# Mixture-of-experts entry norm taken from the transposed rows, with ScalarE split look-ahead, bank placement and the last trip of the GpSimd item loop rearranged

A Trainium2 kernel in raw Bass, reviewed for correctness before it was run.

## The reference

~~~python
import math
import jax, jax.numpy as jnp
from jax import lax
import numpy as np
D_MODEL = 1024
BATCH = 1
SEQ = 256
DEPTH = 2
N_MIXERS = 2
DIFF_HEAD_DIM = 64
DIFF_HEADS = D_MODEL // (2 * DIFF_HEAD_DIM)
MOBA_HEAD_DIM = 64
MOBA_HEADS = D_MODEL // MOBA_HEAD_DIM
MOBA_BLOCK = 256
MOBA_TOPK = 3
Q_BLOCK = 128
MOBA_Q_CHUNK = 16
D_FF = 2816
N_EXPERTS = 8
TOP_K_EXPERTS = 2
D_EXPERT = 3584
NORM_EPS = 1e-6
SUBLN_EPS = 1e-5
N_DIFF_LAYERS = (DEPTH + 1) // 2
N_MOBA_LAYERS = DEPTH // 2
kernel_name = 'hybrid_diffattn_moba_moe_trunk'
def alibi_slopes(n_heads):
    return jnp.asarray(2.0 ** (-8.0 * np.arange(1, n_heads + 1) / n_heads), dtype=jnp.float32)
def rms_norm(x, g, eps=NORM_EPS):
    x32 = x.astype(jnp.float32)
    y = x32 * lax.rsqrt(jnp.mean(x32 * x32, axis=-1, keepdims=True) + eps)
    return (y * g.astype(jnp.float32)).astype(x.dtype)
def swiglu(u, w_gate, w_up, w_down):
    return (jax.nn.silu(u @ w_gate) * (u @ w_up)) @ w_down
def diff_attention(h, w_qkv, w_o, lam, subln, layer_idx):
    B, S, _ = h.shape
    H, d = DIFF_HEADS, DIFF_HEAD_DIM
    q, k, v = jnp.split(h @ w_qkv, 3, axis=-1)
    q = q.reshape(B, S, H, 2, d).transpose(0, 2, 3, 1, 4)
    k = k.reshape(B, S, H, 2, d).transpose(0, 2, 3, 1, 4)
    v = v.reshape(B, S, H, 2 * d).transpose(0, 2, 1, 3)
    lam_init = 0.8 - 0.6 * math.exp(-0.3 * layer_idx)
    l32 = lam.astype(jnp.float32)
    lam_full = jnp.exp(jnp.sum(l32[0] * l32[1])) - jnp.exp(jnp.sum(l32[2] * l32[3])) + lam_init
    slopes = alibi_slopes(H)
    key_pos = jnp.arange(S)
    scale = d ** -0.5
    def query_block(start):
        qb = lax.dynamic_slice_in_dim(q, start, Q_BLOCK, axis=3)
        s = jnp.einsum('bhiqd,bhikd->bhiqk', qb, k).astype(jnp.float32) * scale
        dist = (start + jnp.arange(Q_BLOCK))[:, None] - key_pos[None, :]
        bias = -slopes[:, None, None] * dist.astype(jnp.float32)
        s = jnp.where(dist >= 0, s + bias[None, :, None], -jnp.inf)
        p = jax.nn.softmax(s, axis=-1)
        a = p[:, :, 0] - lam_full * p[:, :, 1]
        return jnp.einsum('bhqk,bhkd->bhqd', a.astype(v.dtype), v)
    o = lax.map(query_block, jnp.arange(0, S, Q_BLOCK))
    o = o.transpose(1, 0, 3, 2, 4).reshape(B, S, H, 2 * d)
    o = rms_norm(o, subln, SUBLN_EPS) * (1.0 - lam_init)
    return o.reshape(B, S, H * 2 * d) @ w_o
def moba_attention(h, w_qkv, w_o):
    B, S, _ = h.shape
    H, d, BLK = MOBA_HEADS, MOBA_HEAD_DIM, MOBA_BLOCK
    q, k, v = jnp.split(h @ w_qkv, 3, axis=-1)
    q = q.reshape(B, S, H, d).transpose(0, 2, 1, 3)
    k = k.reshape(B, S, H, d).transpose(0, 2, 1, 3)
    v = v.reshape(B, S, H, d).transpose(0, 2, 1, 3)
    NB = -(-S // BLK)
    pad = NB * BLK - S
    k_blocks = jnp.pad(k, ((0, 0), (0, 0), (0, pad), (0, 0))).reshape(B, H, NB, BLK, d)
    v_blocks = jnp.pad(v, ((0, 0), (0, 0), (0, pad), (0, 0))).reshape(B, H, NB, BLK, d)
    k_mean = jnp.mean(k_blocks, axis=3)
    k_eff = min(MOBA_TOPK, NB)
    b_idx = jnp.arange(B)[:, None, None, None]
    h_idx = jnp.arange(H)[None, :, None, None]
    slopes = alibi_slopes(H)
    scale = d ** -0.5
    def query_chunk(start):
        qc = lax.dynamic_slice_in_dim(q, start, MOBA_Q_CHUNK, axis=2)
        t = start + jnp.arange(MOBA_Q_CHUNK)
        own = start // BLK
        gate = jnp.einsum('bhqd,bhnd->bhqn', qc, k_mean).astype(jnp.float32)
        gate = jnp.where(jnp.arange(NB) < own, gate, -jnp.inf)
        _, sel = lax.top_k(gate, k_eff)
        valid = jnp.arange(k_eff) < own
        k_sel = k_blocks[b_idx, h_idx, sel]
        v_sel = v_blocks[b_idx, h_idx, sel]
        s_sel = jnp.einsum('bhqd,bhqjsd->bhqjs', qc, k_sel).astype(jnp.float32) * scale
        pos_sel = sel[..., None] * BLK + jnp.arange(BLK)
        dist_sel = (t[:, None, None] - pos_sel).astype(jnp.float32)
        s_sel = jnp.where(valid[:, None], s_sel - slopes[None, :, None, None, None] * dist_sel, -jnp.inf)
        k_own = lax.dynamic_index_in_dim(k_blocks, own, axis=2, keepdims=False)
        v_own = lax.dynamic_index_in_dim(v_blocks, own, axis=2, keepdims=False)
        s_own = jnp.einsum('bhqd,bhsd->bhqs', qc, k_own).astype(jnp.float32) * scale
        dist_own = t[:, None] - (own * BLK + jnp.arange(BLK))[None, :]
        s_own = jnp.where(dist_own >= 0,
                          s_own - slopes[None, :, None, None] * dist_own.astype(jnp.float32),
                          -jnp.inf)
        scores = jnp.concatenate([s_sel.reshape(B, H, MOBA_Q_CHUNK, k_eff * BLK), s_own], axis=-1)
        p = jax.nn.softmax(scores, axis=-1).astype(v.dtype)
        p_sel = p[..., :k_eff * BLK].reshape(B, H, MOBA_Q_CHUNK, k_eff, BLK)
        p_own = p[..., k_eff * BLK:]
        return (jnp.einsum('bhqjs,bhqjsd->bhqd', p_sel, v_sel)
                + jnp.einsum('bhqs,bhsd->bhqd', p_own, v_own))
    o = lax.map(query_chunk, jnp.arange(0, S, MOBA_Q_CHUNK))
    o = o.transpose(1, 0, 3, 2, 4).reshape(B, S, H * d)
    return o @ w_o
def moe_swiglu(h, router, w_gate, w_up, w_down):
    B, S, D = h.shape
    tok = h.reshape(B * S, D)
    logits = (tok @ router).astype(jnp.float32)
    top_v, top_i = lax.top_k(logits, TOP_K_EXPERTS)
    w = jax.nn.softmax(top_v, axis=-1)
    gates = jnp.sum(jax.nn.one_hot(top_i, N_EXPERTS, dtype=jnp.float32) * w[..., None], axis=1)
    out = jnp.zeros_like(tok)
    for e in range(N_EXPERTS):
        out = out + gates[:, e:e + 1].astype(tok.dtype) * swiglu(tok, w_gate[e], w_up[e], w_down[e])
    return out.reshape(B, S, D)
def setup_inputs(seed: int = 0) -> dict:
    key = jax.random.key(seed)
    ks = jax.random.split(key, 18)
    D = D_MODEL
    nrm = jax.random.normal
    return {
        'x': nrm(ks[0], (BATCH, SEQ, D), jnp.float32),
        'norm_mix': 1.0 + 0.02 * nrm(ks[1], (DEPTH, D), jnp.float32),
        'norm_ffn': 1.0 + 0.02 * nrm(ks[2], (DEPTH, D), jnp.float32),
        'diff_w_qkv': nrm(ks[3], (N_DIFF_LAYERS, D, 3 * D), jnp.float32) * D ** -0.5,
        'diff_w_o': nrm(ks[4], (N_DIFF_LAYERS, D, D), jnp.float32) * D ** -0.5,
        'diff_lambda': 0.1 * nrm(ks[5], (N_DIFF_LAYERS, 4, DIFF_HEAD_DIM), jnp.float32),
        'diff_subln': 1.0 + 0.02 * nrm(ks[6], (N_DIFF_LAYERS, 2 * DIFF_HEAD_DIM), jnp.float32),
        'moba_w_qkv': nrm(ks[7], (N_MOBA_LAYERS, D, 3 * D), jnp.float32) * D ** -0.5,
        'moba_w_o': nrm(ks[8], (N_MOBA_LAYERS, D, D), jnp.float32) * D ** -0.5,
        'ffn_w_gate': nrm(ks[9], (N_DIFF_LAYERS, D, D_FF), jnp.float32) * D ** -0.5,
        'ffn_w_up': nrm(ks[10], (N_DIFF_LAYERS, D, D_FF), jnp.float32) * D ** -0.5,
        'ffn_w_down': nrm(ks[11], (N_DIFF_LAYERS, D_FF, D), jnp.float32) * D_FF ** -0.5,
        'moe_router': nrm(ks[12], (N_MOBA_LAYERS, D, N_EXPERTS), jnp.float32) * D ** -0.5,
        'moe_w_gate': nrm(ks[13], (N_MOBA_LAYERS, N_EXPERTS, D, D_EXPERT), jnp.float32) * D ** -0.5,
        'moe_w_up': nrm(ks[14], (N_MOBA_LAYERS, N_EXPERTS, D, D_EXPERT), jnp.float32) * D ** -0.5,
        'moe_w_down': nrm(ks[15], (N_MOBA_LAYERS, N_EXPERTS, D_EXPERT, D), jnp.float32) * D_EXPERT ** -0.5,
        'final_norm': 1.0 + 0.02 * nrm(ks[16], (D,), jnp.float32),
    }
def reference(x, norm_mix, norm_ffn, diff_w_qkv, diff_w_o, diff_lambda, diff_subln,
              moba_w_qkv, moba_w_o, ffn_w_gate, ffn_w_up, ffn_w_down,
              moe_router, moe_w_gate, moe_w_up, moe_w_down, final_norm):
    h = x
    for i in range(DEPTH):
        j = i // N_MIXERS
        u = rms_norm(h, norm_mix[i])
        if i % N_MIXERS == 0:
            mix = diff_attention(u, diff_w_qkv[j], diff_w_o[j], diff_lambda[j], diff_subln[j], i)
        else:
            mix = moba_attention(u, moba_w_qkv[j], moba_w_o[j])
        h = h + mix
        u = rms_norm(h, norm_ffn[i])
        if i % 2 == 0:
            ffn = swiglu(u, ffn_w_gate[j], ffn_w_up[j], ffn_w_down[j])
        else:
            ffn = moe_swiglu(u, moe_router[j], moe_w_gate[j], moe_w_up[j], moe_w_down[j])
        h = h + ffn
    return rms_norm(h, final_norm)
_drawn_inputs = setup_inputs
def setup_inputs(seed=0):
    import zlib
    import numpy as np
    out = dict(_drawn_inputs(seed))
    spreads = {}
    factors = {}
    for name, (base, spread) in spreads.items():
        noise = np.random.default_rng([zlib.crc32(name.encode()), seed]).standard_normal(out[name].shape)
        drawn = base * np.exp(spread * noise) if base else spread * noise
        out[name] = __import__('jax').numpy.asarray(drawn.astype(out[name].dtype))
    for name, factor in factors.items():
        out[name] = (out[name] * factor).astype(out[name].dtype)
    return out
~~~

## The kernel before

This version passed the check below.

Parts that the change does not touch are left out, as marked.

~~~python
import math
from contextlib import ExitStack
import numpy as np
import concourse.bass as bass
from concourse import mybir
F32 = mybir.dt.float32
F32R = mybir.dt.float32r
I32 = mybir.dt.int32
U32 = mybir.dt.uint32
ALU = mybir.AluOpType
ACT = mybir.ActivationFunctionType
AX = mybir.AxisListType
P = 128
GROUP = 512
RING = 7
HL = 12
AHEAD = 8
LO_AHEAD = 6
GS = 8
SLOT = GS * GROUP
BIG = 1e30
def trunk(nc, x, norm_mix, norm_ffn, diff_w_qkv, diff_w_o, diff_lambda, diff_subln, moba_w_qkv, moba_w_o,
          ffn_w_gate, ffn_w_up, ffn_w_down, moe_router, moe_w_gate, moe_w_up, moe_w_down, final_norm, out):
    _, T, D = x.shape
    TB = T // P
    KD = D // P
    FF = ffn_w_gate.shape[2]
    E, DE = moe_w_gate.shape[1], moe_w_gate.shape[3]
    W = 512
    NF = -(-FF // W)
    NE = DE // W
    FBW = W // P
    PAIRS = D // P
    UNITS = PAIRS * TB
    EPS, SUB_EPS, SUB = 1e-6, 1e-5, 1.0 - (0.8 - 0.6 * math.exp(0.0))
    LAM_INIT = 0.8 - 0.6 * math.exp(0.0)
    SCALE = 64 ** -0.5
# ... lines 38 to 45 left out
    QKV = [("qk", 0), ("v", 0), ("qk", 1), ("qk", 2), ("v", 1), ("qk", 3)]
# ... lines 47 to 69 left out
    NS = len(slots)
# ... lines 71 to 73 left out
    NG = first_group[NS]
    STEPS = UNITS + 2
    FIRST_WO = 12
    FILL = [[3] * 8 + [2] * 4 + [2, 2, 1, 1, 2, 3], [3] * 8 + [2] * 4 + [2, 2, 1, 1, 2, 2]]
    TURN_AT = {9: 0, 11: 1}
# ... lines 79 to 98 left out
    IS = len(item_slots)
    IG = GS * IS
    MAX_ITEMS = E + 3
    LAST_TURN = GS * item_slot["down", NE - 2] + 4
    LAST_GATHER = GS * item_slot["down", NE - 1] + 2
    assert IS % RING == 0 and IG % HL == 0 and all(g == GS for _, g in slots[-RING:])
    assert NG % 4 == 0 and all(g % 4 == 0 for _, g in slots)
    with ExitStack() as ctx:
        def sb(name, shape, dt=F32, stack=ctx):
            return stack.enter_context(nc.sbuf_tensor(name, shape, dt))
        def sem(name):
            return ctx.enter_context(nc.semaphore(name))
# ... lines 111 to 209 left out
        psA = ctx.enter_context(nc.psum_tensor("psA", [P, 2, W], F32))
        psB = ctx.enter_context(nc.psum_tensor("psB", [P, 2, W], F32))
        psY = ctx.enter_context(nc.psum_tensor("psY", [P, 4, W], F32))
        x_rows = nc.dram_tensor("x_rows", [T + 1, D], F32, kind="Internal").ap()
        out_rows_of = nc.dram_tensor("out_rows_of", [(MAX_ITEMS + 1) * P, D], F32, kind="Internal").ap()
        table_of = nc.dram_tensor("table_of", [(MAX_ITEMS + 2) * P, 3], F32, kind="Internal").ap()
# ... lines 216 to 324 left out
        def hid_parts(c):
            if c % 2 == 0:
                return hhi, hlo
            return [t[:, :, :].rearrange("p (b a) n -> p b (a n)", a=2) for t in (ihi, ilo)]
        def blocks(t, first, n):
            return t[:, first:first + n, :].rearrange("p k t -> p (k t)")
        def T_part(which, first, n):
# ... lines 332 to 371 left out
        ATTN = [1, 4]
        TURNS = {0: 0, 1: 4, 4: 8}
        GAIN_ROW = (0, 2 * KD, KD, 3 * KD)
        NORM_OF = {0: 0, 2: 1, 3: 2}
        ADDED = {2: 0, 3: 4}
        PARTS = [(half, tb) for half in range(2) for tb in range(TB)]
# ... lines 378 to 381 left out
        def raw_block(b, q):
            return psY[:, q, :] if b == 0 else blocks(resT, 2 * q, 2)
        def four(ps):
            return ps[:, :, :].rearrange("p b (a t) -> p (b a) t", t=T)
        def row_bank(half, tb):
            return psY[:, tb, :] if half == 0 else (psY[:, 2, :], psB[:, 1, :])[tb]
        sq_first, sq_next = blocks(hidT, 0, 2), blocks(hidT, 2, 2)
        raw_sq = (sq_first, sq_next, rowbuf[:, 1, 0:W], rowbuf[:, 1, W:D])
        SUMMED = 4 * 3 + 3
        def slot_bank(q):
            return psY[:, 2 + q, :]
        def first_bank(q):
            return psA[:, 1, :] if q == 0 else slot_bank(q)
        @block.sync
        def _(sp):
            for tb in range(TB):
                sp.dma_start(rowbuf[:, tb, :], x[0, tb * P:(tb + 1) * P, :]).then_inc(x_in[tb], 16)
            for s, (src, groups) in enumerate(slots):
                if s == 2:
                    sp.dma_start(lam, diff_lambda[0].partition_broadcast(P)).then_inc(lam_in, 16)
# ... lines 402 to 405 left out
                if s in paired:
                    dst = dst.rearrange("p (k a n) -> p k a n", a=2, n=T)
                    first = 0
                    if s == 0:
                        for j in range(3):
                            ks = slice(2 * j, 2 * j + 2)
                            for a in range(2):
                                sp.dma_start(dst[:, ks, a, :], src[:, ks, a, :]).then_inc(head_in[j], 16)
                        first = 6
                    for a in range(2):
                        sp.dma_start(dst[:, first:, a, :], src[:, first:, a, :]).then_inc(slot_full[s % RING], 16)
                else:
                    dst = dst.rearrange("p (k n) -> p k n", n=src.shape[2])
                    sp.dma_start(dst, src).then_inc(slot_full[s % RING], 16)
            used_past = sp.alloc_register("used_past")
            sp.reg_mov(used_past, NG + GS * (1 - RING))
            def load(r, dst, src):
                sp.wait_ge(group_used, used_past)
                sp.dma_start(dst, src).then_inc(slot_full[r], 16)
                sp.reg_add(used_past, used_past, GS)
            def item(i, e):
# ... lines 427 to 453 left out
        def _(act):
# ... lines 455 to 468 left out
            def squares(b, q):
# ... lines 470 to 473 left out
                if q >= 2 and b:
                    act.wait_ge(sq_added, 4 * NORM_OF[b] + q - 1)
                part = raw_sq[q if b == 0 else min(q, 1)]
                nc.scalar.activation(part, blocks(resT, 2 * q, 2), ACT.Square, scale=D ** -0.5).then_inc(sq_done, 1)
            def normed_hi(b, q):
                if b == 0:
# ... lines 480 to 506 left out
            def copy_probT(layer, u):
# ... lines 508 to 510 left out
                if u >= 2:
                    act.wait_ge(pv_done, n - 1)
                nc.scalar.copy(probsT[:, u % 2, 0:blocks, :], psY[:, 2, 0:blocks * P]).then_inc(probT_out, 1)
            def head_square(u):
                pair, tb = u // TB, u % TB
# ... lines 516 to 519 left out
                nc.scalar.activation(junk[:, :], rowbuf[:, tb, pair * P:(pair + 1) * P], ACT.Square,
                                     accum_out=head_ssq[:, pair // 2, at:at + 1]).then_inc(o_ssq, 1)
            def split_qk(layer, j):
                n = 2 * (4 * layer + j)
                if j >= 2:
                    act.wait_ge(score_done, UNITS * layer + 4 * (j - 1))
                for a, (dst, src) in enumerate(((q_hi, q_raw), (k_hi, k_raw))):
                    act.wait_ge(qk_raw, n + a + 1)
                    nc.scalar.copy(dst[j % 2][:, :, :], src[j % 2][:, :, :]).then_inc(qk_hi, 1)
            def copy_values(layer, idx):
                half = QKV[idx][1]
                act.wait_ge(norm_set, 2 * layer + 1)
                act.wait_ge(group_used, first_group[first_slot["qkv", layer] + idx + 1])
                ps = psA if idx % 2 == 0 else psB
# ... lines 534 to 546 left out
            for q in range(KD // 2):
                act.wait_ge(xlo_done, q + 1)
                nc.scalar.copy(blocks(resT, 2 * q, 2), psY[:, q, :]).then_inc(resT_set, 1)
            for layer in range(2):
                s0 = first_slot["qkv", layer]
# ... lines 552 to 557 left out
                if layer == 0:
                    act.wait_ge(lam_dot, 1)
                    nc.scalar.activation(small[:, 2:4], small[:, 0:2], ACT.Exp).then_inc(lam_exp, 1)
                split_qk(layer, 0)
                for t in range(STEPS):
# ... lines 563 to 588 left out
                    if t == UNITS:
                        heads_hi(ATTN[layer], 2, 3)
                end = first_group[first_slot["wo", layer] + 2]
                split_to(end)
                heads_hi(ATTN[layer], 3, 4)
                if layer == 1:
                    break
                split_to(end - 2 + AHEAD)
                for q in range(2):
                    normed_hi(2, q)
                split_to(end + AHEAD)
                for q in range(2, 4):
                    normed_hi(2, q)
# ... lines 602 to 604 left out
                for c in range(NF):
                    w = width[c]
                    split_to(first_group[gate_slot[c] + 1] + AHEAD + (0 if c else 4))
                    act.wait_ge(gate_done, c + 1)
                    nc.scalar.activation(flat(hidT, w), flat(hidT, w), ACT.Silu).then_inc(silu_done, 1)
                    last = down_slot[c - 1] if 0 < c < NF - 1 else up_slot[c]
                    split_to(first_group[last + 1] + AHEAD)
# ... lines 612 to 626 left out
            nc.scalar.copy(count[:, 1, :], before[:, :]).then_inc(count_set, 1)
            def item_split(i, first, last):
                for m in range(first, last, 2):
                    j, g = m // GS, m % GS
# ... lines 631 to 634 left out
            def gather_hi(i, q, bank):
                act.wait_ge(gather_mm, 2 * i + (q + 1))
                for a in range(4):
                    col = GAIN_ROW[3] + 4 * q + a
                    ins = nc.scalar.activation(ihi[:, 4 * q + a, :], bank[:, a * P:(a + 1) * P], ACT.Copy,
                                               scale=gain_cols[:, col:col + 1])
                ins.then_inc(ihi_done, 1)
            def hidden_hi(i, c):
                act.wait_ge(m_hidT, i * NE + (c + 1))
                nc.scalar.copy(hhi[:, :, place_of(c)], psB[:, 1, :].rearrange("p (b t) -> p b t", t=P)).then_inc(m_hhi, 1)
            def raw_hi(first, n):
                nc.scalar.copy(T_part(0, first, n), blocks(resT, first, n)).then_inc(thi_done, n)
            def raw_square(q):
                nc.scalar.activation(raw_sq[q], blocks(resT, 2 * q, 2), ACT.Square, scale=D ** -0.5).then_inc(sq_done, 1)
            split_to(NG)
            item_split(0, 0, AHEAD - 2)
            for q in range(2):
                act.wait_ge(block_added, 2 * q + 2)
                raw_hi(2 * q, 2)
            raw_square(0)
            act.wait_ge(block_added, 6)
            raw_hi(4, 2)
            raw_square(1)
            raw_square(2)
            for k in range(6, KD):
                act.wait_ge(block_added, k + 1)
                raw_hi(k, 1)
            raw_square(3)
            act.wait_ge(logit_mm, 1)
            nc.scalar.copy(logitT[:, :], psA[0:2 * E, 0, 0:T]).then_inc(logitT_out, 1)
            act.wait_ge(rowT_mm, TB)
            act.wait_ge(sq_added, SUMMED - 1)
            nc.scalar.copy(rowbuf[:, :, 0:W], psY[:, 0:TB, :]).then_inc(rows_set, 1)
            nc.scalar.activation(small[:, 8:9], ones[:, 0:1], ACT.Silu)
            act.wait_ge(pos_mm, 2)
            nc.scalar.copy(pos[:, TB, :], psB[:, 0, 0:E]).then_inc(pos_set, 1)
            act.wait_ge(first_set, 1)
            nc.scalar.copy(pos[:, 0:TB, :], psA[:, 0, 0:TB * E].rearrange("p (b e) -> p b e", e=E)).then_inc(pos_set, 1)
            item_split(0, AHEAD - 2, AHEAD)
            act.wait_ge(zero_set, 1)
            act.dma_start(out_rows_of[E * P:(MAX_ITEMS + 1) * P, :].rearrange("(b p) n -> p b n", p=P),
# ... lines 676 to 679 left out
            with act.Fori(0, n) as i:
                item_split(i, AHEAD, AHEAD + 2)
                act.wait_ge(gate_set, i + 1)
                act.wait_ge(y_stored, 16 * (i + 1))
                act.wait_ge(group_used, used_at(i, 0))
                nc.scalar.activation(out_row(0), psY[:, 0:2, :].rearrange("p b n -> p (b n)"), ACT.Copy,
                                     scale=gate_of_slot[:, 0:1]).then_inc(y_out, 1)
                done = AHEAD + 2
                for c in range(NE):
                    stop = GS * (item_slot["gate", c] + 1) + AHEAD
                    item_split(i, done, stop)
                    done = stop
                    if c:
                        hidden_hi(i, c - 1)
                    if c == 0:
                        act.wait_ge(rs_set, i + 1)
                    act.wait_ge(group_used, used_at(i, stop - AHEAD))
                    nc.scalar.activation(hid, psA[:, 0, :], ACT.Silu, scale=rs_of_slot[:, 0:1]).then_inc(m_silu, 1)
                stop = LAST_TURN + AHEAD
                item_split(i, done, stop)
                hidden_hi(i, NE - 1)
                gather_hi(i + 1, 0, slot_bank(0))
                item_split(i, stop, IG)
                item_split(i + 1, 0, AHEAD // 2)
                gather_hi(i + 1, 1, slot_bank(1))
                item_split(i + 1, AHEAD // 2, AHEAD)
            act.wait_ge(gate_set, n + 1)
            for half in range(2):
                act.wait_ge(group_used, used_at(n, 4 * half - 4))
                nc.scalar.activation(yhi[:, half * W:(half + 1) * W], psY[:, half, :], ACT.Copy,
                                     scale=gate_of_slot[:, 0:1]).then_inc(yhi_done, 1)
            act.dma_start(gain, final_norm.partition_broadcast(P)).then_inc(gain_in, 16)
            for part, (half, tb) in enumerate(PARTS):
                act.wait_ge(add_done, part + 1)
                cs = slice(half * W, (half + 1) * W)
                nc.scalar.activation(out_row(tb)[:, cs], rowbuf[:, tb, cs], ACT.Square, scale=D ** -0.5,
                                     accum_out=ssq[:, half, tb:tb + 1]).then_inc(ssq_done, 1)
            act.wait_ge(rstd_done, 1)
            for tb in range(TB):
                act.wait_ge(out_gained, tb + 1)
                part = out_row(tb)[:, 0:W]
                nc.scalar.activation(part, part, ACT.Copy, scale=rstd[:, 1, tb:tb + 1]).then_inc(out_first, 1)
        @block.gpsimd
        def _(pool):
# ... lines 724 to 753 left out
            nc.gpsimd.tensor_tensor(q_scale[:, 1, :], q_scale[:, 1, :], repeat(second_head[:, 0], 1, PAIRS),
                                    ALU.mult).then_inc(scales_set, 1)
            def root(norm, at):
                pool.wait_ge(norm_eps, norm + 1)
                nc.gpsimd.tensor_tensor(at, at, halfneg[:, 0:TB], ALU.pow).then_inc(norm_set, 1)
            root(0, rstd_all[:, T:T + TB])
            for q in range(4):
                pool.wait_ge(o_ssq, (q + 1) * UNITS // 4)
                at = head_rstd[:, q, :]
                link(nc.gpsimd.tensor_scalar(at, head_ssq[:, q, :], 1.0 / P, SUB_EPS, ALU.mult, ALU.add))
                nc.gpsimd.tensor_tensor(at, at, halfneg[:, 0:2 * TB], ALU.pow).then_inc(o_rstd, 1)
            for norm in range(1, 3):
                root(norm, rstd_all[:, T:T + TB])
# ... lines 767 to 782 left out
            nc.gpsimd.memset(over4[:, 0:4], 0.0)
            nc.gpsimd.tensor_scalar(first_place[:, :], expert_no[:, :], float(P), None, ALU.mult)
            nc.gpsimd.tensor_scalar(jump_base[:, :], expert_no[:, :], -float(P), float(P * (E - 1)), ALU.mult,
                                    ALU.add).then_inc(scales_set, 1)
            tt = nc.gpsimd.tensor_tensor
            tt(sum_parts[:, :], ident[0:2 * E, 0:E], ident[0:2 * E, E:2 * E], ALU.add).then_inc(scales_set, 1)
            pool.wait_ge(sq_done, 4 * 3 + 2)
            tt(raw_sq[0], raw_sq[0], raw_sq[1], ALU.add).then_inc(sq_added, 1)
            root(3, rstd[:, 0, :])
            pool.wait_ge(pos_set, 1)
            link(nc.gpsimd.tensor_scalar(over[:, 5:5 + E], pos[:, 2, :], float(P), None, ALU.is_gt))
            link(tt(over2[:, 2:2 + E], over[:, 4:4 + E], over[:, 3:3 + E], ALU.add))
            link(tt(over4[:, 4:4 + E], over2[:, 2:2 + E], over2[:, 0:E], ALU.add))
            link(tt(over_before[:, :], over4[:, 4:4 + E], over4[:, 0:E], ALU.add))
            link(tt(extra_f[:, 0:1], over_before[:, E - 1:E], over[:, 4 + E:5 + E], ALU.add))
            nc.gpsimd.tensor_copy(extra[:, 0:1], extra_f[:, 0:1]).then_inc(table_set, 1)
            pool.wait_ge(rows_set, 1)
            pool.wait_ge(rows_next, 1)
            for tb in range(TB):
                pool.dma_start(x_rows[tb * P:(tb + 1) * P, :], rowbuf[:, tb, :]).then_inc(scratch_set, 16)
            for s in range(3):
                ins = nc.gpsimd.tensor_scalar(hit[:, s, :], over_before[:, :], float(s), None, ALU.is_equal)
            link(ins)
            link(tt(hit[:, :, :], hit[:, :, :], repeat(over[:, 5:5 + E], 1, 3), ALU.mult))
            link(tt(hit[:, :, :], hit[:, :, :], repeat(expert_no[:, :], 1, 3), ALU.mult))
            for w in (4, 2):
                link(tt(hit[:, :, 0:w], hit[:, :, 0:w], hit[:, :, w:2 * w], ALU.add))
            link(tt(extra_f[:, 1:4], hit[:, :, 0], hit[:, :, 1], ALU.add))
            nc.gpsimd.tensor_copy(extra[:, 1:4], extra_f[:, 1:4]).then_inc(table_set, 1)
            link(nc.gpsimd.tensor_scalar(jump[:, :], over_before[:, :], float(P), None, ALU.mult))
            link(tt(jump[:, :], jump[:, :], jump_base[:, :], ALU.add))
            pool.wait_ge(pos_set, 2)
            link(nc.gpsimd.tensor_scalar(far[:, :, :], pos[:, 0:TB, :], float(P), None, ALU.is_ge))
# ... lines 816 to 826 left out
            link(tt(wtmp[:, 0, :], wtmp[:, 0, :], rstd[:, 0, :], ALU.mult))
            link(tt(wtmp[:, 0, :], euler[:, :], wtmp[:, 0, :], ALU.pow))
            link(nc.gpsimd.tensor_scalar(wtmp[:, 1, :], wtmp[:, 0, :], 1.0, None, ALU.add))
            link(tt(pairs[:, 0, :, 1], wtmp[:, 1, :], minus_one[:, :], ALU.pow))
            tt(pairs[:, 1, :, 1], pairs[:, 0, :, 1], wtmp[:, 0, :], ALU.mult).then_inc(pairs_set, 1)
            pool.wait_ge(pairs_set, 1)
            pool.wait_ge(scratch_set, 16 * 4)
            for a in range(2):
                for tb in range(TB):
                    nc.gpsimd.indirect_dma_start(table_of[:, :], bass.IndirectOffsetOnAxis(row_of[:, a, tb:tb + 1], 0),
                                                 pairs[:, a, tb, :], None).then_inc(pairs_out, 16)
            pool.wait_ge(pairs_out, 16 * 4)
            pool.dma_start(table[:, :, :], table_of.rearrange("(b p) c -> p b c", p=P)).then_inc(table_in, 16)
            pool.wait_ge(table_in, 16)
            n = n_items(pool)
            with pool.Fori(0, n) as i:
                pool.wait_ge(y_out, i + 1)
                nc.gpsimd.tensor_copy(gate_of_slot[:, :], table[:, bass.ds(i + 1, 1), 1]).then_inc(gate_set, 1)
                pool.wait_ge(gather_mm, 2 * i + 2)
                nc.gpsimd.tensor_copy(token_of[:, :], table[:, bass.ds(i + 2, 1), 0]).then_inc(token_set, 1)
                pool.wait_ge(table_in, 16)
                pool.wait_ge(token_set, i + 1)
                nc.gpsimd.indirect_dma_start(slot_rows[:, :], None, x_rows[:, :],
                                             bass.IndirectOffsetOnAxis(token_of[:, 0:1], 0)).then_inc(slot_rows_in, 16)
                pool.wait_ge(m_hid, i * NE + NE)
                nc.gpsimd.tensor_copy(rs_of_slot[:, :], table[:, bass.ds(i + 2, 1), 2]).then_inc(rs_set, 1)
            nc.gpsimd.tensor_copy(last_token[:, 0:1], table[:, bass.ds(n, 1), 0])
            link(nc.gpsimd.tensor_copy(last_token[:, 1:2], table[:, bass.ds(n, 1), 0]))
            pool.wait_ge(y_stored, 16 * (n + 1))
            link(tt(last_token[:, 1:2], last_token[:, 1:2], minus_block[:, :], ALU.add))
            for tb in range(TB):
                nc.gpsimd.tensor_scalar(pickT[:, tb * P:(tb + 1) * P], slotno[:, :], last_token[:, tb:tb + 1], None,
                                        ALU.is_equal).then_inc(pickT_set, 1)
            for a in range(2):
                if a:
                    pool.wait_ge(back_in, 16 * TB)
                for tb in range(TB):
                    nc.gpsimd.indirect_dma_start(rowbuf[:, tb, :], None, out_rows_of[:, :],
                                                 bass.IndirectOffsetOnAxis(row_of[:, a, tb:tb + 1], 0),
                                                 compute_op=ALU.add).then_inc(back_in, 16)
            at = rstd[:, 1, :]
            pool.wait_ge(ssq_done, 2)
            link(nc.gpsimd.tensor_scalar(at, ssq[:, 0, :], EPS, None, ALU.add))
            pool.wait_ge(ssq_done, 4)
            link(tt(at, at, ssq[:, 1, :], ALU.add))
            tt(at, at, halfneg[:, 0:TB], ALU.pow).then_inc(rstd_done, 1)
        @block.vector
        def _(dve):
# ... lines 875 to 908 left out
            def add_block(bank, q, signal, n=1):
                r = blocks(resT, 2 * q, 2)
                nc.vector.tensor_tensor(r, bank, r, ALU.add).then_inc(signal, n)
            def add_squares(norm, q, part):
                dve.wait_ge(sq_done, 4 * norm + q + 1)
                if q >= 2:
                    dve.wait_ge(sq_added, 4 * norm + q - 1)
                nc.vector.tensor_tensor(sq_first, sq_first, part, ALU.add).then_inc(sq_added, 1)
            def sum_squares(norm):
                for q in range(1, KD // 2):
                    add_squares(norm, q, sq_next if norm else raw_sq[q])
                dve.wait_ge(sq_added, 4 * norm + 3)
                nc.vector.tensor_tensor(sq_next[:, 0:T], sq_first[:, 0:T], sq_first[:, T:2 * T], ALU.add).then_inc(sq_added, 1)
            def norm_column(norm):
                dve.wait_ge(norm_mm, norm + 1)
                if norm < 3:
                    dst, src = rstd_all[:, T:T + TB], psY[:, 3, T:T + TB]
                else:
                    dst, src = rstd[:, 0, :], psY[:, 3, 0:TB * 64].rearrange("p (b n) -> p b n", n=64)[:, :, 0]
                nc.vector.tensor_scalar(dst, src, EPS, None, ALU.add).then_inc(norm_eps, 1)
            def norm_diagonals(norm):
                dve.wait_ge(norm_set, norm + 1)
                for tb in range(TB):
                    ins = nc.vector.tensor_scalar(hidT[:, 3, tb * P:(tb + 1) * P], ident[:, :],
                                                  rstd_all[:, T + tb:T + tb + 1], None, ALU.mult)
                ins.then_inc(norm_diag, 1)
            def norm_spread(norm):
                dve.wait_ge(spread_mm, norm + 1)
                link(nc.vector.tensor_copy(rstd_all[:, 0:T], psY[:, 3, 0:T]))
            def copy_qk(layer, idx):
                j = QKV[idx][1]
# ... lines 940 to 949 left out
                nc.vector.tensor_tensor(k_raw[j % 2][:, :, :], ps[:, 1, :].rearrange("p (a t) -> p a t", t=T),
                                        repeat(rstd_all[:, 0:T], 1, 2), ALU.mult).then_inc(qk_raw, 1)
            def halve_qk(layer, idx):
                j = QKV[idx][1]
# ... lines 954 to 959 left out
            def minima(layer, u):
# ... lines 961 to 964 left out
                for i in range(2):
                    s = psY[:, i, 0:keys]
                    nc.vector.tensor_tensor_reduce(
                        out=s, in0=s, in1=d, scale=slopes[layer][2 * (u // TB) + i], scalar=3e38, op0=ALU.add,
                        op1=ALU.min, accum_out=score_min[:, layer, u, i:i + 1]).then_inc(min_done, 1)
            def combine(u):
                keys = (u % TB + 1) * P
# ... lines 972 to 1139 left out
            dve.wait_ge(block_done, 2)
            add_block(psB[:, 0, :], 2, block_added, 2)
            for q in range(2):
                raw_lo(2 * q, 2)
            dve.wait_ge(group_used, NG)
            for a in range(2):
                r = resT[:, 6 + a, :]
                nc.vector.tensor_tensor(r, psB[:, 1, a * T:(a + 1) * T], r, ALU.add).then_inc(block_added, 1)
            raw_lo(4, 2)
            for a in range(2):
                raw_lo(6 + a, 1)
            dve.wait_ge(sq_done, 4 * 3 + 4)
            dve.wait_ge(sq_added, SUMMED - 2)
            nc.vector.tensor_tensor(raw_sq[1], raw_sq[2], raw_sq[3], ALU.add).then_inc(sq_added, 1)
            dve.wait_ge(sq_added, SUMMED - 1)
            nc.vector.tensor_tensor(raw_sq[0], raw_sq[0], raw_sq[1], ALU.add).then_inc(sq_added, 1)
            dve.wait_ge(logit_mm, 2)
            for tb in range(TB):
                ins = nc.vector.max(top[:, tb, :], psA[:, 1, tb * E:(tb + 1) * E])
            link(ins)
            for tb in range(TB):
                ins = nc.vector.max_index(top_at[:, tb, :], top[:, tb, :], psA[:, 1, tb * E:(tb + 1) * E])
            link(ins)
            link(nc.vector.tensor_copy(top_atf[:, :, :], top_at[:, :, :]))
            link(nc.vector.tensor_tensor(chosen[:, :, :, :], repeat(repeat(expert_no[:, :], 1, TB), 1, 2),
                                         repeat(top_atf[:, :, 0:2].rearrange("p b a -> p a b"), 3, E), ALU.is_equal))
            nc.vector.tensor_tensor(member[:, :, :], chosen[:, 0, :, :], chosen[:, 1, :, :], ALU.add).then_inc(member_set, 1)
            norm_column(3)
            dve.wait_ge(member_set, 1)
            dve.wait_ge(pos_mm, 1)
            nc.vector.scalar_tensor_tensor(
                out=first[:, :], in0=psA[:, 0, 0:TB * E].rearrange("p (b e) -> p b e", e=E)[:, :, 0], scalar=1.0,
                in1=f(member[:, :, 0]), op0=ALU.add, op1=ALU.mult).then_inc(first_set, 1)
            dve.wait_ge(first_set, 1)
            for tb in range(TB):
                nc.vector.tensor_scalar(pick[:, tb, :], slotno[:, :], first[:, tb:tb + 1], -1.0, ALU.subtract,
                                        ALU.is_equal).then_inc(pick_set, 1)
            dve.wait_ge(sq_added, SUMMED)
            for tb in range(TB):
                dve.wait_ge(rowT_mm, TB + tb + 1)
                ins = nc.vector.tensor_copy(rowbuf[:, tb, W:D], row_bank(1, tb))
            ins.then_inc(rows_next, 1)
            def gather_lo(i, q, bank):
                dve.wait_ge(ihi_done, 2 * i + (q + 1))
                for a in range(4):
                    k, col = 4 * q + a, GAIN_ROW[3] + 4 * q + a
                    nc.vector.scalar_tensor_tensor(
                        out=ilo[:, k, :], in0=bank[:, a * P:(a + 1) * P], scalar=gain_cols[:, col:col + 1],
                        in1=f(ihi[:, k, :]), op0=ALU.mult, op1=ALU.subtract).then_inc(ilo_done, 1)
            def hidden_lo(i, c):
                dve.wait_ge(m_hhi, i * NE + (c + 1))
                nc.vector.tensor_tensor(hlo[:, :, place_of(c)], psB[:, 1, :].rearrange("p (b t) -> p b t", t=P),
                                        f(hhi[:, :, place_of(c)]), ALU.subtract).then_inc(m_hlo, 1)
            dve.wait_ge(norm_mm, 5)
            nc.vector.tensor_copy(rs_of_slot[:, :], psB[:, 0, T:T + 1]).then_inc(rs_set, 1)
            gather_lo(0, 0, first_bank(0))
            n = n_items(dve)
            with dve.Fori(0, n) as i:
                gather_lo(i, 1, slot_bank(1))
                item_halve(i, AHEAD - 2, AHEAD, 2)
                done = AHEAD
                for c in range(NE):
                    stop = GS * (item_slot["gate", c] + 1) + AHEAD
                    item_halve(i, done, stop, 4 if c else 2)
                    if c:
                        hidden_lo(i, c - 1)
                    done, stop = stop, GS * (item_slot["up", c] + 1) + AHEAD
                    item_halve(i, done, stop)
                    done = stop
                    dve.wait_ge(m_silu, i * NE + (c + 1))
                    if c == 0:
                        dve.wait_ge(rs_set, i + 1)
                    dve.wait_ge(group_used, used_at(i, stop - AHEAD))
                    nc.vector.scalar_tensor_tensor(out=hid, in0=psB[:, 0, :], scalar=rs_of_slot[:, 0:1], in1=hid,
# ... lines 1214 to 1241 left out
        def _(pe):
# ... lines 1243 to 1247 left out
            def turn_heads(b, first, last):
                for q in range(first, last):
# ... lines 1250 to 1262 left out
                    ins.then_inc(turn_done, 1)
            def sum_norm(norm):
                pe.wait_ge(sq_added, 4 * norm + 4)
                if norm == 0:
                    pe.wait_ge(xlo_done, 4)
                total = hidT[:, 2, :]
                for tb in range(TB):
                    ins = mm(psY[:, 3, T + tb:T + tb + 1], total[:, tb * P:(tb + 1) * P], ones[:, 0:1], start=True, stop=True)
                ins.then_inc(norm_mm, 1)
            def spread_norm(norm):
                pe.wait_ge(norm_diag, norm + 1)
                mm(psY[:, 3, 0:T], ones[:, :], hidT[:, 3, :], start=True, stop=True).then_inc(spread_mm, 1)
            def cols_group(s, g, b, ps):
                n = first_group[s] + g
# ... lines 1277 to 1366 left out
            def weigh_values(layer, u):
# ... lines 1368 to 1379 left out
                ins.then_inc(pv_done, 1)
            def keep_clock(n, bank=None):
                for _ in range(n):
                    nc.tensor.transpose((psB[:, 1, :] if bank is None else bank)[:, 0:P], ident[:, :], ident[:, :])
# ... lines 1384 to 1469 left out
            def turn_rows(half, tb):
                for k in range(4 * half, 4 * half + 4):
                    ins = nc.tensor.transpose(row_bank(half, tb)[:, k % 4 * P:(k % 4 + 1) * P],
                                              resT[:, k, tb * P:(tb + 1) * P], ident[:, :])
                ins.then_inc(rowT_mm, 1)
            def logits(first, last):
                for k in range(first, last):
# ... lines 1477 to 1487 left out
            pe.wait_ge(logitT_out, 1)
            for tb in range(TB):
                ins = mm(psA[:, 1, tb * E:(tb + 1) * E], logitT[:, tb * P:(tb + 1) * P], sum_parts[:, :], start=True, stop=True)
            ins.then_inc(logit_mm, 1)
            for tb in range(TB):
                turn_rows(1, tb)
            pe.wait_ge(sq_added, SUMMED)
            for tb in range(TB):
                for a in range(2):
                    ins = mm(psY[:, 3, tb * 64:(tb + 1) * 64], raw_sq[0][:, a * T + tb * P:a * T + (tb + 1) * P], ones[:, 0:64],
                             start=a == 0, stop=a == 1)
            ins.then_inc(norm_mm, 1)
            pe.wait_ge(count_set, 1)
            pe.wait_ge(member_set, 1)
            mm(psA[:, 0, 0:E], count[:, 1, :], member[:, 0, :], start=True, stop=True)
            mm(psA[:, 0, E:2 * E], count[:, 1, :], member[:, 1, :], start=True, stop=False)
            mm(psA[:, 0, E:2 * E], count[:, 0, :], member[:, 0, :], start=False, stop=True).then_inc(pos_mm, 1)
            mm(psB[:, 0, 0:E], count[:, 0, :], member[:, 0, :], start=True, stop=False)
            mm(psB[:, 0, 0:E], count[:, 0, :], member[:, 1, :], start=False, stop=True).then_inc(pos_mm, 1)
            def gather_first(q):
                for tb in range(TB):
                    if q == 0:
                        pe.wait_ge(pick_set, tb + 1)
                    for k in range(4 * q, 4 * q + 4):
                        ins = mm(first_bank(q)[:, (k % 4) * P:(k % 4 + 1) * P], rowbuf[:, tb, k * P:(k + 1) * P], pick[:, tb, :],
                                 start=tb == 0 and k % 4 == 0, stop=tb == TB - 1, skip_group_check=True)
                ins.then_inc(gather_mm, 1)
# ... lines 1515 to 1525 left out
            def item_slot_products(i, j):
# ... lines 1527 to 1533 left out
                for g in range(GS):
# ... lines 1535 to 1550 left out
                    else:
                        ps = (psA if kind == "gate" else psB)[:, 0, :]
                        ins = three(ps, ihi[:, g, :], ilo[:, g, :], wh, wl, g == 0, g == KD - 1)
                    if g % 2:
                        ins.then_inc(group_used, 2)
            pe.wait_ge(rows_set, 1)
            gather_first(0)
            pe.wait_ge(norm_set, 4)
            pe.wait_ge(pos_set, 2)
            for tb in range(TB):
                ins = mm(psB[:, 0, T:T + 1], pick[:, tb, :], rstd[:, 0, tb:tb + 1], start=tb == 0, stop=tb == TB - 1)
            ins.then_inc(norm_mm, 1)
            pe.wait_ge(rows_next, 1)
            gather_first(1)
            pe.wait_ge(rs_set, 1)
            n = n_items(pe)
            with pe.Fori(0, n) as i:
                for j, (kind, c) in enumerate(item_slots):
                    item_slot_products(i, j)
                    if kind == "gate" and c:
                        hidden_turn(i, c - 1)
# ... lines 1572 to 1581 left out
_INS = ["x", "norm_mix", "norm_ffn", "diff_w_qkv", "diff_w_o", "diff_lambda", "diff_subln", "moba_w_qkv", "moba_w_o",
        "ffn_w_gate", "ffn_w_up", "ffn_w_down", "moe_router", "moe_w_gate", "moe_w_up", "moe_w_down", "final_norm"]
def kernel(**inputs):
# ... lines 1585 to 1588 left out
    for name in _INS:
        a = np.ascontiguousarray(inputs[name])
        arrays[f"in_{name}"] = a
        args.append(nc.dram_tensor(f"in_{name}", a.shape, mybir.dt.from_np(a.dtype), kind="ExternalInput").ap())
    args.append(nc.dram_tensor("out", inputs["x"].shape, F32, kind="ExternalOutput").ap())
# ... lines 1594 to 1596 left out
~~~

## The change

The norm before the experts no longer squares the transposed residual and sums it through VectorE, GpSimd and TensorE. ScalarE squares each transposed row bank with `accum_out=ssq`, and GpSimd turns the two halves into `rstd`. This frees TensorE and VectorE work, lets `gather_first(1)` start earlier, and moves the per-slot scale product to `psB[:, 1, 0:1]`. In the item loop ScalarE splits weights two to four groups further ahead around `hidden_hi`. GpSimd peels its last trip so the gather-back of finished rows overlaps the last item.

~~~diff
--- before.py
+++ after.py
@@ -386,9 +386,8 @@
         def row_bank(half, tb):
             return psY[:, tb, :] if half == 0 else (psY[:, 2, :], psB[:, 1, :])[tb]
         sq_first, sq_next = blocks(hidT, 0, 2), blocks(hidT, 2, 2)
         raw_sq = (sq_first, sq_next, rowbuf[:, 1, 0:W], rowbuf[:, 1, W:D])
-        SUMMED = 4 * 3 + 3
         def slot_bank(q):
             return psY[:, 2 + q, :]
         def first_bank(q):
             return psA[:, 1, :] if q == 0 else slot_bank(q)
@@ -591,8 +590,9 @@
                 end = first_group[first_slot["wo", layer] + 2]
                 split_to(end)
                 heads_hi(ATTN[layer], 3, 4)
                 if layer == 1:
+                    nc.scalar.activation(small[:, 8:9], ones[:, 0:1], ACT.Silu)
                     break
                 split_to(end - 2 + AHEAD)
                 for q in range(2):
                     normed_hi(2, q)
@@ -643,30 +643,33 @@
                 act.wait_ge(m_hidT, i * NE + (c + 1))
                 nc.scalar.copy(hhi[:, :, place_of(c)], psB[:, 1, :].rearrange("p (b t) -> p b t", t=P)).then_inc(m_hhi, 1)
             def raw_hi(first, n):
                 nc.scalar.copy(T_part(0, first, n), blocks(resT, first, n)).then_inc(thi_done, n)
-            def raw_square(q):
-                nc.scalar.activation(raw_sq[q], blocks(resT, 2 * q, 2), ACT.Square, scale=D ** -0.5).then_inc(sq_done, 1)
+            def row_square(half, tb):
+                n = TB * half + tb
+                act.wait_ge(rowT_mm, n + 1)
+                if n >= 2:
+                    act.wait_ge(sq_done, 4 * 3 + n - 1)
+                nc.scalar.activation(raw_sq[n % 2], row_bank(half, tb), ACT.Square, scale=D ** -0.5,
+                                     accum_out=ssq[:, half, tb:tb + 1]).then_inc(sq_done, 1)
             split_to(NG)
             item_split(0, 0, AHEAD - 2)
             for q in range(2):
                 act.wait_ge(block_added, 2 * q + 2)
                 raw_hi(2 * q, 2)
-            raw_square(0)
             act.wait_ge(block_added, 6)
             raw_hi(4, 2)
-            raw_square(1)
-            raw_square(2)
             for k in range(6, KD):
                 act.wait_ge(block_added, k + 1)
                 raw_hi(k, 1)
-            raw_square(3)
+            row_square(0, 0)
             act.wait_ge(logit_mm, 1)
             nc.scalar.copy(logitT[:, :], psA[0:2 * E, 0, 0:T]).then_inc(logitT_out, 1)
             act.wait_ge(rowT_mm, TB)
-            act.wait_ge(sq_added, SUMMED - 1)
             nc.scalar.copy(rowbuf[:, :, 0:W], psY[:, 0:TB, :]).then_inc(rows_set, 1)
-            nc.scalar.activation(small[:, 8:9], ones[:, 0:1], ACT.Silu)
+            row_square(0, 1)
+            for tb in range(TB):
+                row_square(1, tb)
             act.wait_ge(pos_mm, 2)
             nc.scalar.copy(pos[:, TB, :], psB[:, 0, 0:E]).then_inc(pos_set, 1)
             act.wait_ge(first_set, 1)
             nc.scalar.copy(pos[:, 0:TB, :], psA[:, 0, 0:TB * E].rearrange("p (b e) -> p b e", e=E)).then_inc(pos_set, 1)
@@ -686,21 +689,23 @@
                                      scale=gate_of_slot[:, 0:1]).then_inc(y_out, 1)
                 done = AHEAD + 2
                 for c in range(NE):
                     stop = GS * (item_slot["gate", c] + 1) + AHEAD
-                    item_split(i, done, stop)
-                    done = stop
+                    item_split(i, done, stop + 2)
+                    done = stop + 2
                     if c:
                         hidden_hi(i, c - 1)
+                        item_split(i, done, stop + 4)
+                        done = stop + 4
                     if c == 0:
                         act.wait_ge(rs_set, i + 1)
                     act.wait_ge(group_used, used_at(i, stop - AHEAD))
                     nc.scalar.activation(hid, psA[:, 0, :], ACT.Silu, scale=rs_of_slot[:, 0:1]).then_inc(m_silu, 1)
                 stop = LAST_TURN + AHEAD
-                item_split(i, done, stop)
+                item_split(i, done, stop + 2)
                 hidden_hi(i, NE - 1)
+                item_split(i, stop + 2, IG)
                 gather_hi(i + 1, 0, slot_bank(0))
-                item_split(i, stop, IG)
                 item_split(i + 1, 0, AHEAD // 2)
                 gather_hi(i + 1, 1, slot_bank(1))
                 item_split(i + 1, AHEAD // 2, AHEAD)
             act.wait_ge(gate_set, n + 1)
@@ -785,18 +790,21 @@
             nc.gpsimd.tensor_scalar(jump_base[:, :], expert_no[:, :], -float(P), float(P * (E - 1)), ALU.mult,
                                     ALU.add).then_inc(scales_set, 1)
             tt = nc.gpsimd.tensor_tensor
             tt(sum_parts[:, :], ident[0:2 * E, 0:E], ident[0:2 * E, E:2 * E], ALU.add).then_inc(scales_set, 1)
-            pool.wait_ge(sq_done, 4 * 3 + 2)
-            tt(raw_sq[0], raw_sq[0], raw_sq[1], ALU.add).then_inc(sq_added, 1)
-            root(3, rstd[:, 0, :])
+            pool.wait_ge(sq_done, 4 * 3 + TB)
+            link(nc.gpsimd.tensor_scalar(rstd[:, 0, :], ssq[:, 0, :], EPS, None, ALU.add))
             pool.wait_ge(pos_set, 1)
             link(nc.gpsimd.tensor_scalar(over[:, 5:5 + E], pos[:, 2, :], float(P), None, ALU.is_gt))
             link(tt(over2[:, 2:2 + E], over[:, 4:4 + E], over[:, 3:3 + E], ALU.add))
             link(tt(over4[:, 4:4 + E], over2[:, 2:2 + E], over2[:, 0:E], ALU.add))
             link(tt(over_before[:, :], over4[:, 4:4 + E], over4[:, 0:E], ALU.add))
             link(tt(extra_f[:, 0:1], over_before[:, E - 1:E], over[:, 4 + E:5 + E], ALU.add))
             nc.gpsimd.tensor_copy(extra[:, 0:1], extra_f[:, 0:1]).then_inc(table_set, 1)
+            pool.wait_ge(sq_done, 4 * 3 + 2 * TB)
+            link(tt(rstd[:, 0, :], rstd[:, 0, :], ssq[:, 1, :], ALU.add))
+            tt(rstd[:, 0, :], rstd[:, 0, :], halfneg[:, 0:TB], ALU.pow).then_inc(norm_set, 1)
+            pool.wait_ge(norm_set, 4)
             pool.wait_ge(rows_set, 1)
             pool.wait_ge(rows_next, 1)
             for tb in range(TB):
                 pool.dma_start(x_rows[tb * P:(tb + 1) * P, :], rowbuf[:, tb, :]).then_inc(scratch_set, 16)
@@ -838,19 +846,22 @@
             pool.wait_ge(pairs_out, 16 * 4)
             pool.dma_start(table[:, :, :], table_of.rearrange("(b p) c -> p b c", p=P)).then_inc(table_in, 16)
             pool.wait_ge(table_in, 16)
             n = n_items(pool)
-            with pool.Fori(0, n) as i:
+            def next_rows(i):
                 pool.wait_ge(y_out, i + 1)
                 nc.gpsimd.tensor_copy(gate_of_slot[:, :], table[:, bass.ds(i + 1, 1), 1]).then_inc(gate_set, 1)
                 pool.wait_ge(gather_mm, 2 * i + 2)
                 nc.gpsimd.tensor_copy(token_of[:, :], table[:, bass.ds(i + 2, 1), 0]).then_inc(token_set, 1)
                 pool.wait_ge(table_in, 16)
                 pool.wait_ge(token_set, i + 1)
                 nc.gpsimd.indirect_dma_start(slot_rows[:, :], None, x_rows[:, :],
                                              bass.IndirectOffsetOnAxis(token_of[:, 0:1], 0)).then_inc(slot_rows_in, 16)
+            with pool.Fori(0, n - 1) as i:
+                next_rows(i)
                 pool.wait_ge(m_hid, i * NE + NE)
                 nc.gpsimd.tensor_copy(rs_of_slot[:, :], table[:, bass.ds(i + 2, 1), 2]).then_inc(rs_set, 1)
+            next_rows(n - 1)
             nc.gpsimd.tensor_copy(last_token[:, 0:1], table[:, bass.ds(n, 1), 0])
             link(nc.gpsimd.tensor_copy(last_token[:, 1:2], table[:, bass.ds(n, 1), 0]))
             pool.wait_ge(y_stored, 16 * (n + 1))
             link(tt(last_token[:, 1:2], last_token[:, 1:2], minus_block[:, :], ALU.add))
@@ -920,13 +931,9 @@
                 dve.wait_ge(sq_added, 4 * norm + 3)
                 nc.vector.tensor_tensor(sq_next[:, 0:T], sq_first[:, 0:T], sq_first[:, T:2 * T], ALU.add).then_inc(sq_added, 1)
             def norm_column(norm):
                 dve.wait_ge(norm_mm, norm + 1)
-                if norm < 3:
-                    dst, src = rstd_all[:, T:T + TB], psY[:, 3, T:T + TB]
-                else:
-                    dst, src = rstd[:, 0, :], psY[:, 3, 0:TB * 64].rearrange("p (b n) -> p b n", n=64)[:, :, 0]
-                nc.vector.tensor_scalar(dst, src, EPS, None, ALU.add).then_inc(norm_eps, 1)
+                nc.vector.tensor_scalar(rstd_all[:, T:T + TB], psY[:, 3, T:T + TB], EPS, None, ALU.add).then_inc(norm_eps, 1)
             def norm_diagonals(norm):
                 dve.wait_ge(norm_set, norm + 1)
                 for tb in range(TB):
                     ins = nc.vector.tensor_scalar(hidT[:, 3, tb * P:(tb + 1) * P], ident[:, :],
@@ -1147,13 +1154,8 @@
                 nc.vector.tensor_tensor(r, psB[:, 1, a * T:(a + 1) * T], r, ALU.add).then_inc(block_added, 1)
             raw_lo(4, 2)
             for a in range(2):
                 raw_lo(6 + a, 1)
-            dve.wait_ge(sq_done, 4 * 3 + 4)
-            dve.wait_ge(sq_added, SUMMED - 2)
-            nc.vector.tensor_tensor(raw_sq[1], raw_sq[2], raw_sq[3], ALU.add).then_inc(sq_added, 1)
-            dve.wait_ge(sq_added, SUMMED - 1)
-            nc.vector.tensor_tensor(raw_sq[0], raw_sq[0], raw_sq[1], ALU.add).then_inc(sq_added, 1)
             dve.wait_ge(logit_mm, 2)
             for tb in range(TB):
                 ins = nc.vector.max(top[:, tb, :], psA[:, 1, tb * E:(tb + 1) * E])
             link(ins)
@@ -1163,9 +1165,8 @@
             link(nc.vector.tensor_copy(top_atf[:, :, :], top_at[:, :, :]))
             link(nc.vector.tensor_tensor(chosen[:, :, :, :], repeat(repeat(expert_no[:, :], 1, TB), 1, 2),
                                          repeat(top_atf[:, :, 0:2].rearrange("p b a -> p a b"), 3, E), ALU.is_equal))
             nc.vector.tensor_tensor(member[:, :, :], chosen[:, 0, :, :], chosen[:, 1, :, :], ALU.add).then_inc(member_set, 1)
-            norm_column(3)
             dve.wait_ge(member_set, 1)
             dve.wait_ge(pos_mm, 1)
             nc.vector.scalar_tensor_tensor(
                 out=first[:, :], in0=psA[:, 0, 0:TB * E].rearrange("p (b e) -> p b e", e=E)[:, :, 0], scalar=1.0,
@@ -1173,11 +1174,10 @@
             dve.wait_ge(first_set, 1)
             for tb in range(TB):
                 nc.vector.tensor_scalar(pick[:, tb, :], slotno[:, :], first[:, tb:tb + 1], -1.0, ALU.subtract,
                                         ALU.is_equal).then_inc(pick_set, 1)
-            dve.wait_ge(sq_added, SUMMED)
             for tb in range(TB):
-                dve.wait_ge(rowT_mm, TB + tb + 1)
+                dve.wait_ge(sq_done, 4 * 3 + TB + tb + 1)
                 ins = nc.vector.tensor_copy(rowbuf[:, tb, W:D], row_bank(1, tb))
             ins.then_inc(rows_next, 1)
             def gather_lo(i, q, bank):
                 dve.wait_ge(ihi_done, 2 * i + (q + 1))
@@ -1189,11 +1189,11 @@
             def hidden_lo(i, c):
                 dve.wait_ge(m_hhi, i * NE + (c + 1))
                 nc.vector.tensor_tensor(hlo[:, :, place_of(c)], psB[:, 1, :].rearrange("p (b t) -> p b t", t=P),
                                         f(hhi[:, :, place_of(c)]), ALU.subtract).then_inc(m_hlo, 1)
-            dve.wait_ge(norm_mm, 5)
-            nc.vector.tensor_copy(rs_of_slot[:, :], psB[:, 0, T:T + 1]).then_inc(rs_set, 1)
             gather_lo(0, 0, first_bank(0))
+            dve.wait_ge(norm_mm, 4)
+            nc.vector.tensor_copy(rs_of_slot[:, :], psB[:, 1, 0:1]).then_inc(rs_set, 1)
             n = n_items(dve)
             with dve.Fori(0, n) as i:
                 gather_lo(i, 1, slot_bank(1))
                 item_halve(i, AHEAD - 2, AHEAD, 2)
@@ -1490,14 +1490,8 @@
                 ins = mm(psA[:, 1, tb * E:(tb + 1) * E], logitT[:, tb * P:(tb + 1) * P], sum_parts[:, :], start=True, stop=True)
             ins.then_inc(logit_mm, 1)
             for tb in range(TB):
                 turn_rows(1, tb)
-            pe.wait_ge(sq_added, SUMMED)
-            for tb in range(TB):
-                for a in range(2):
-                    ins = mm(psY[:, 3, tb * 64:(tb + 1) * 64], raw_sq[0][:, a * T + tb * P:a * T + (tb + 1) * P], ones[:, 0:64],
-                             start=a == 0, stop=a == 1)
-            ins.then_inc(norm_mm, 1)
             pe.wait_ge(count_set, 1)
             pe.wait_ge(member_set, 1)
             mm(psA[:, 0, 0:E], count[:, 1, :], member[:, 0, :], start=True, stop=True)
             mm(psA[:, 0, E:2 * E], count[:, 1, :], member[:, 1, :], start=True, stop=False)
@@ -1554,16 +1548,15 @@
                     if g % 2:
                         ins.then_inc(group_used, 2)
             pe.wait_ge(rows_set, 1)
             gather_first(0)
+            pe.wait_ge(rows_next, 1)
+            gather_first(1)
             pe.wait_ge(norm_set, 4)
             pe.wait_ge(pos_set, 2)
             for tb in range(TB):
-                ins = mm(psB[:, 0, T:T + 1], pick[:, tb, :], rstd[:, 0, tb:tb + 1], start=tb == 0, stop=tb == TB - 1)
+                ins = mm(psB[:, 1, 0:1], pick[:, tb, :], rstd[:, 0, tb:tb + 1], start=tb == 0, stop=tb == TB - 1)
             ins.then_inc(norm_mm, 1)
-            pe.wait_ge(rows_next, 1)
-            gather_first(1)
-            pe.wait_ge(rs_set, 1)
             n = n_items(pe)
             with pe.Fori(0, n) as i:
                 for j, (kind, c) in enumerate(item_slots):
                     item_slot_products(i, j)
~~~

## The check

The check is the build for the chip, then a run in the instruction-level simulator with its race detector on. The run must end, and the outputs must be finite and agree with the reference within bounds. The ways it can end:

A. it passes
B. a data race: two accesses to the same memory (SBUF, PSUM or DRAM) that nothing orders, a PSUM bank conflict among them
C. a semaphore race: a wait that different increments can meet, or an increment or clear that is not ordered with a wait and can change what the wait sees
D. deadlock or hang: instructions wait on each other for ever, whether the build finds the cycle, the simulator stops, or the run times out
E. NaN or inf turns up in an output or on the way
F. wrong values: finite, but they differ from the reference by more than the check allows
G. a read of memory that was never written or still holds another tile's data, or an access out of bounds
H. the build refuses the kernel: no space, an operand or instruction that the hardware rules do not allow, or a check of the builder such as low-precision accumulation
I. the chip stops the program with an error

## The review, before the run

**Norm counts.** Norms 0 to 2 leave `sq_done` at 12, and the four `row_square` calls bring it to 16. GpSimd waits for 14 (both first halves) and then 16. VectorE waits for 15 and 16. `norm_mm` stands at 3 and the slot product makes it 4, which VectorE now awaits. `norm_set` reaches 4 through the explicit `pow`. No visible wait asks for `sq_added` above 12, `norm_eps` 4 or `norm_mm` 5.

**Numerics.** With `scale=D ** -0.5` the two half sums add up to the mean square. EPS is added once, then `pow` with `halfneg`. The final norm uses the same form.

**Scratch.** Only `raw_sq[0]` and `raw_sq[1]` are written now. Reuse at n = 2 and 3 waits for `sq_done` 13 and 14, which are the writes of n = 0 and 1. The `rowbuf` parts are no longer scratch here, so dropping the `SUMMED - 1` wait before the `rows_set` copy is sound.

**PSUM banks.**
- `psY[:, 2, :]` and `psB[:, 1, :]`: TensorE transposes, ScalarE squares after `rowT_mm`, and VectorE copies only after that square's `sq_done`. The two readers never share a bank at one time.
- `psB[:, 1, 0:1]` is written after `rows_next`, so both earlier readers are done. The next writer is `hidden_turn(0, 0)`, which needs VectorE's first `hid`. VectorE's `rs_of_slot` copy comes before that, and `hid` waits for `rs_set` 1. TensorE's removed `rs_set` wait is therefore covered. `up` uses bank 0, whose reader is covered by `pos_set` 2.
- `psY[:, 3, :]`: `gather_first(1)` follows `rows_next`, and the old norm column there is gone.

**Start-up cycles.** `row_square(0, 0)` needs `rowT_mm` 1. The first-half transposes must precede TensorE's `logitT_out` wait, since only second-half ones follow it, and the `raw_hi` work they depend on is already issued. GpSimd's `sq_done` waits precede `pos_set` 1 in ScalarE's order. VectorE's `gather_lo(0, 0)` needs only the first gather. No cycle found.

**Split look-ahead.** The calls are contiguous: 10 to 18, 18 to 34, 34 to 36, up to 156, then 166, 168, and the next item.
- The hi ring holds 12 groups. Splitting to `stop + 2` needs groups through the gate's end minus 2.
- Splitting to `stop + 4` needs the gate's end, which the silu wait asks for anyway. `hidden_turn(c - 1)` follows that gate directly.
- At the tail, 166 needs 154 used and the last turn sits at 156. The last pair needs 156, and TensorE runs on to 160 before it needs the final hidden block.
- The old code split 10 to 16 in one call, with no `group_used` wait before it beyond `used_at(i, 0)`, so ring waits must live inside `item_split`, whose body is not shown.

**Peeled trip.** `rs_set` totals 1 + (n − 1) = n, and its last waits ask for n. `gate_set`, `token_set` and `slot_rows_in` still get n increments from `next_rows`. n is at least 8. Index `i + 2` becomes n + 1, inside the `MAX_ITEMS + 2` blocks.

**Early gather-back.** GpSimd no longer waits for the last `m_hid`. `y_stored` at 16(n + 1) covers the zero fill and all n stores. The last item's block is at least E and zero-filled, and its real rows come through `pickT`. The earlier reads of `rowbuf` are closed by `scratch_set` and `gather_mm`.

**Silu preload.** It writes an unused column of `small`, after the last exponential.

**Least trusted.** The early `pickT` and `rowbuf` writes during the last item would race if hidden allocations shared `pickT` with item buffers. A buffer free after the last `m_hid` but busy before it is hard to name. The register expression `n - 1` as a loop bound is next.

Chances: A 0.82, B 0.06, C 0.02, D 0.04, E 0.01, F 0.02, G 0.01, H 0.02, I 0.00.

Forecast: A

## The result

The version passed the check. It also gave the right result on a Trainium2 chip.

## Which parts matter

Each of these was run through the same check:

- the change without its part at lines 690 to 799 (from `item_split(i, done, stop)`) of the kernel before: failed with a data race ("RaceCondition: Single-core race (core 0) / READ(hidT) without proper synchronization with prior op WRITE(hidT) which is Activation instruction #353, but this READ is only synchronized with Activation instructions through #352. / Prior Instruction I-1215 : ACT Activation wait:S[sq_done]>=13 out=[dt.float32@hidT_set:[[1024, 128], [1, 512]], dt.float32@ssq_set+2:[[4, 128], [1, 1]]] in=[dt.float32@psY_set+1024:[[2048, 128], [1, 512]], 0, 0.03125, 0] func=ActivationFunctionType.Square  update:S[sq_done]++1")

## Why

The version passed the check and was right on a Trainium2 chip. One run with a part left out shows how closely the new norm has to agree across the engines.

**The scratch and its reader (decided by a run).** ScalarE writes `raw_sq[n % 2]`, so four squares share two areas of `hidT`. Reuse waits only for the earlier write: `act.wait_ge(sq_done, 4 * 3 + n - 1)`, which is 13 for n = 2 and 14 for n = 3. That wait by itself does not cover a read of the squares by another engine. In the new code no printed line makes such a read, because GpSimd takes only the sums in `ssq`.

The run with lines 690 to 799 of the old kernel kept puts the old GpSimd reader back: it waits for `sq_done` 14 and then runs `tt(raw_sq[0], raw_sq[0], raw_sq[1], ALU.add)`. The race report names the write it collides with. That write waits for `sq_done` 13, reads `psY_set+1024` (two banks of 512, so `psY[:, 2, :]`) and writes its sum to `ssq_set+2`. This is `row_square(1, 0)`, with n = 2, and it overwrites `raw_sq[0]`.

A wait for 14 covers the squares n = 0 and 1 and not this one, which agrees with "only synchronized with Activation instructions through #352". The report does not name the reader; the GpSimd add is the one in the printed code that fits. Past the race, the old `root(3, ...)` would wait for a fourth `norm_eps`, and nothing shown still gives it once `norm_column(3)` is gone (not run).

**The sums.** GpSimd reads `ssq[:, 0, :]` after 14 and `ssq[:, 1, :]` after 16. The squares n = 2 and 3 write other columns than the first read. Each half already carries 1/D through `scale=D ** -0.5`, and EPS enters once.

**PSUM banks.** VectorE copies `row_bank(1, tb)` after `sq_done` 15 and 16, the ends of the squares of those same banks. Waiting only for `rowT_mm`, as before, would let ScalarE and VectorE read one bank together (not run).

`row_square(0, 1)` reads `psY[:, 1, :]` after `rows_set` has been signalled, so `rows_set` alone no longer frees that bank. TensorE also waits for `rows_next` and for `norm_set` 4, and both lie behind `sq_done` 16.

The slot product in `psB[:, 1, 0:1]` comes after `rows_next`, hence after VectorE's copy of that bank.

**Look-ahead.** In the c ≥ 1 trips the split reaches `stop + 4`, where `stop - AHEAD` is the end of the gate's groups. That is 8 + 4 = 12 groups past this end, exactly HL. If HL is the depth of the ring of split weights, as the review took it, the last split needs no group beyond the gate. Two more would need a group of the next slot to be used before the silu (not run).

**Last trip.** `rs_set` gets 1 + (n − 1) increments, and its highest wait in the loops is n. `next_rows(n - 1)` keeps the other signals at their old counts.

**Not settled.** The part left out also held ScalarE's new item splits, so no run tests those alone. The early `pickT` and `rowbuf` writes of the last trip have no run of their own either. The bodies of `item_split`, `hidden_turn` and the call sites of `keep_clock`, which writes `psB[:, 1, :]` by default, are not printed. For these the pass itself is the evidence.

## On a chip

The PSUM page of the Trainium skill says that two engines on one bank and quadrant at once are not arbitrated: the chip raises an error, and colliding reads can return wrong data. The new norm passes `psY[:, 2, :]` and `psB[:, 1, :]` from TensorE to ScalarE to VectorE, so it depends on the waits at chip timing as well as in the simulator. The chip result given is right; how many runs or other inputs it covers is not shown.

## The review in hindsight

The forecast was right. The step nearest to the one run with a part left out was the count of `sq_done`: it fixed the base at 12, took the four squares to 16, and checked every reader against 14, 15 and 16. The "Scratch" paragraph gave the reuse waits 13 and 14 correctly and noted that only two areas are written now.

It did not spell out why those waits are enough, which is that no other engine reads the squares any more. The race in the run with the old GpSimd add kept fits a breach of this condition.

One bank was left unclosed. `row_square(0, 1)` now reads `psY[:, 1, :]` after the `rows_set` increment, and the review did not say what keeps TensorE's next write to that bank behind it. TensorE's waits for `rows_next` and `norm_set` 4 do.

The place it trusted least, the early `pickT` and `rowbuf` writes, gave no trouble in the passing run. No run tests it by itself.

## What to carry to other kernels

When a reduction changes its form, check the producer's reuse wait against every reader that remains. Waiting for one's own earlier write does not by itself cover another engine's read of that scratch; here an old reader left in place raced with the third write. Compare the count the reader waits for with the number of the write that reuses the area: a wait for 14 does not cover a write that may start at 13. Starting that write at 14 would not put it behind the read either; with such a reader the reuse needs a signal given after the read.
